# A change to a kernel

A Trainium2 kernel in raw Bass. Each change is traced through the code before it is run; then its result is given, and at the end why.

## The inputs

From the reference program:

~~~python
D_MODEL = 2048
BATCH = 1
SEQ = 256
DEPTH = 1
GRID_W = 64
CTX_LEN = 256
RWKV_HEADS = 16
RWKV_HEAD_DIM = 64
RWKV_WIDTH = RWKV_HEADS * RWKV_HEAD_DIM
DECAY_LORA = 96
ICL_LORA = 96
GATE_LORA = 64
RWKV_GN_EPS = 64e-5
GLA_HEADS = 4
GLA_KEY_DIM = 128
GLA_VAL_DIM = 256
GLA_QK_WIDTH = GLA_HEADS * GLA_KEY_DIM
GLA_V_WIDTH = GLA_HEADS * GLA_VAL_DIM
GLA_GATE_LORA = 16
GLA_TAU = 16.0
GLA_CHUNK = 64
GLA_NORM_EPS = 1e-5
D_FF_RAW = -(-8 * D_MODEL // 3)
D_FF = -(-D_FF_RAW // 256) * 256
NORM_EPS = 1e-6
RWKV_SPLITS = (RWKV_WIDTH, RWKV_WIDTH, RWKV_WIDTH, DECAY_LORA, DECAY_LORA, ICL_LORA, ICL_LORA, GATE_LORA)
GLA_SPLITS = (GLA_QK_WIDTH, GLA_QK_WIDTH, GLA_V_WIDTH, GLA_V_WIDTH, GLA_GATE_LORA, GLA_GATE_LORA)
RWKV_IN = sum(RWKV_SPLITS)
MIX_IN = RWKV_IN + sum(GLA_SPLITS)
N_IN = MIX_IN + 2 * D_MODEL
kernel_name = 'hybrid_rwkv7_gla_gated_dit_block'
~~~

The reference program's inputs, by name, type and shape:

~~~text
x: float32 [1, 256, 2048]
c: float32 [1, 2048]
ctx: float32 [1, 256, 2048]
c_ctx: float32 [2048]
ada_w: float32 [1, 2048, 12288]
ada_b: float32 [1, 12288]
norm_pre_mix: float32 [1, 2048]
norm_post_mix: float32 [1, 2048]
norm_pre_ffn: float32 [1, 2048]
norm_post_ffn: float32 [1, 2048]
w_in: float32 [1, 2048, 10720]
shift_mu: float32 [1, 3520]
rwkv_w0: float32 [1, 2, 1024]
rwkv_w2: float32 [1, 2, 96, 1024]
rwkv_a0: float32 [1, 2, 1024]
rwkv_a2: float32 [1, 2, 96, 1024]
rwkv_g2: float32 [1, 64, 1024]
rwkv_k_k: float32 [1, 1024]
rwkv_k_a: float32 [1, 1024]
rwkv_r_k: float32 [1, 16, 64]
rwkv_ln_g: float32 [1, 1024]
rwkv_ln_b: float32 [1, 1024]
w_rwkv_up: float32 [1, 1024, 2048]
gla_alpha_up: float32 [1, 2, 16, 512]
gla_alpha_b: float32 [1, 2, 512]
gla_norm_g: float32 [1, 1024]
w_gla_up: float32 [1, 1024, 2048]
w_out: float32 [1, 2048, 2048]
ffn_w_gate: float32 [1, 2048, 5632]
ffn_w_up: float32 [1, 2048, 5632]
ffn_w_down: float32 [1, 5632, 2048]
~~~

## The kernel

This version passes the check below. Parts that the changes do not touch are left out, as marked.

~~~python
import math
from contextlib import ExitStack
import concourse.bass as bass
from concourse import mybir
D = 2048
SEQ = 256
CTX = 256
GRID_W = 64
GRID_H = SEQ // GRID_W
RH, RD = 16, 64
RW = RH * RD
LORA = 96
GLORA = 64
GH, GK, GV = 4, 128, 256
GQW, GVW = GH * GK, GH * GV
GLR = 16
FF = 5632
P = 128
KT = D // P
TOK = CTX + SEQ
RWKV_IN = 3 * RW + 4 * LORA + GLORA
MIX_IN = RWKV_IN + 2 * GQW + 2 * GVW + 2 * GLR
PAIRS = RW // P
C = 64
NCH = TOK // C
NORM_EPS = 1e-6
# ... lines 27 to 47 left out
N_PX = 86
LORA_COLS = [3 * RW + LORA * n for n in range(5)]
LORA_TILES = [[(3 * RW + P * n, P)] for n in range(3)]
LORA_TILES += [[(3 * RW + 3 * P, RWKV_IN - 3 * RW - 3 * P), (RWKV_IN + 2 * GQW + 2 * GVW, 2 * GLR)]]
LORA_WIDE = [sum(w for _, w in tile) for tile in LORA_TILES]
def lora_rows(px, at, n):
    return px.rearrange("f p t -> (f p) t")[T_LORA * P + at:T_LORA * P + at + n, :]
RAW = 4
TILE = 2048
KH = 8
LATE = 2 * KT
LATE_N = 6 * KT - LATE
LATE_CW = 2048
LATE_FOLDS = LATE_N * P // LATE_CW
def b32(ap):
    return ap.bitcast(f32)
def hybrid_block(nc, A, out):
# ... lines 65 to 68 left out
    def sem(name):
        live.append(nc.alloc_semaphore(name=name))
        return live[-1]
# ... lines 72 to 86 left out
    px = dram("px_scratch", (N_PX, P, TOK))
# ... lines 88 to 93 left out
    def alloc(stack, name, shape, dt=f32):
        return stack.enter_context(nc.sbuf_tensor(name, shape, dt))
    def psum(stack, name, cols):
        cols = -(-cols // 512) * 512
        return stack.enter_context(nc.psum_tensor(name, [P, cols], f32))
    with top:
        ident = alloc(top, "ident", [P, P])
        ones = alloc(top, "ones", [P, P])
        head_ones = alloc(top, "head_ones", [P, P])
        prm = alloc(top, "prm", [P, PROWS * P])
        modv = alloc(top, "modv", [P, 6 * KT, 2])
# ... lines 105 to 108 left out
        def col(name, n=0, w=1):
            return prm[:, COL[name] + n:COL[name] + n + w]
        class Raw:
            def __init__(self, tag, slots):
                self.slots = slots
                self.landed = [nc.alloc_semaphore(name=f"{tag}_w_landed{n}") for n in range(RAW)]
# ... lines 115 to 134 left out
            def load(self, eng, src, m, t, shape):
                s = m % self.R
                if self.prefetched and isinstance(t, int) and t < self.R:
                    return
                if not (isinstance(t, int) and t < self.R):
                    lo = self.lo_odd if m % 2 else self.lo_even
                    eng.wait_ge(lo, halves(t, 1 - self.R // 2))
                w = shape[0] * shape[1]
                eng.dma_start(self.raw[:, s, 0:w].rearrange("p (k n) -> p k n", k=shape[0]), src)\
                   .then_inc(self.landed[s], 16)
            def load_beside(self, eng, sources, m, t):
                s, wide = m % self.R, sum(n for _, n in sources)
                eng.wait_ge(self.lo_odd if m % 2 else self.lo_even, halves(t, 1 - self.R // 2))
                at = 0
                for src, n in sources:
                    eng.dma_start(self.raw[:, s, 0:KT * wide].rearrange("p (k n) -> p k n", k=KT)[:, :, at:at + n], src)\
                       .then_inc(self.landed[s], 16)
                    at += n
# ... lines 153 to 157 left out
            def split_hi(self, act, m, t, w=TILE, extra=0):
                s = m % self.R
                act.wait_ge(self.landed[s], landings(t, self.landed_before + 16 * extra))
                if not (isinstance(t, int) and t < self.S):
                    act.wait_ge(self.used, t - self.S + 1)
                act.activation(self.hi[:, m % self.S, 0:w], self.raw[:, s, 0:w], ACT.Copy)\
                   .then_inc(self.hi_done, 1)
            def split_lo(self, eng, m, t, w=TILE):
                s = m % self.R
                eng.wait_ge(self.hi_done, t + 1)
                eng.tensor_tensor(self.lo[:, m % self.S, 0:w], self.raw[:, s, 0:w],
                                  b32(self.hi[:, m % self.S, 0:w]), ALU.subtract)\
                   .then_inc(self.lo_odd if m % 2 else self.lo_even, 1)
            def wait_split(self, pe, m, t):
                pe.wait_ge(self.lo_odd if m % 2 else self.lo_even, halves(t, 1))
        class Tile:
            def __init__(self, i, per, const):
                self.i, self.per, self.const = i, per, const
# ... lines 176 to 196 left out
        def mm3(pe, o, wh, wl, xh, xl, first, last):
            pe.matmul(o, wh, xh, start=first, stop=False)
            pe.matmul(o, wh, xl, start=False, stop=False)
            return pe.matmul(o, wl, xh, start=False, stop=last)
        def mm_wide(pe, o, wh, wl, x, k, first, last):
            both, hi = o.rearrange("p (a t) -> p a t", a=2), o[:, 0:SEQ]
# ... lines 203 to 207 left out
        ph_hx, ph_h = ExitStack(), ExitStack()
        tail_at = -(-nc.sbuf_base // 32) * 32
        with ph_hx:
# ... lines 211 to 220 stand in the diff
                raw.close()
                end_phase()
# ... lines 223 to 229 left out
def phase_inputs(nc, A, env):
    alloc, psum, sem, col = (env[k] for k in ("alloc", "psum", "sem", "col"))
    ident, ones, head_ones, prm, modv = (env[k] for k in ("ident", "ones", "head_ones", "prm", "modv"))
    h_hi, h_lo = env["h_hi"], env["h_lo"]
    one_minus_mu, half_mu, one_minus_ka = env["one_minus_mu"], env["half_mu"], env["one_minus_ka"]
    raw, siluc = env["raw"], env["siluc"]
# ... lines 236 to 251 left out
        q, at = COL[name], 0
# ... lines 253 to 256 left out
    s_const = sem("i_constants_made")
    s_prow = sem("i_param_rows_landed")
    s_prmT = sem("i_params_transposed")
    s_prm = sem("i_params_ready")
# ... lines 261 to 272 stand in the diff
    s_rowc = sem("i_ada_row_copied")
# ... lines 274 to 277 left out
    s_hh = sem("i_h_hi_ready")
    s_hl, s_hlo = sem("i_h_lo_even_ready"), sem("i_h_lo_odd_ready")
    ada = A["ada_w"].rearrange("a (k p) n -> p (a k) n", p=P)
    CW = 512
    PANELS = LATE * P // CW
    TILES = 4 * PANELS
    def panel(p):
        return p // 2 + PANELS // 2 * (p % 2)
    with ExitStack() as st:
        prow = alloc(st, "prow", [P, PROWS, P])
        xt = alloc(st, "xt", [P, 2, D])
        fm = alloc(st, "fm", [P, KT, TOK])
# ... lines 290 to 305 stand in the diff
            eng.tensor_tensor(h_lo[:, k, :], hbuf[:, k % 2, :], b32(h_hi[:, k, :]), ALU.subtract)\
               .then_inc(done_sem, 1)
        tokens = [(xt[:, 0], A["ctx"][0, 0:P, :]), (xt[:, 1], A["ctx"][0, P:2 * P, :]),
                  (x_rows[:, 0], A["x"][0, 0:P, :]), (x_rows[:, 1], A["x"][0, P:2 * P, :])]
        with nc.Block() as block:
# ... lines 311 to 333 left out
            def _(sp):
                for n, (to, src) in enumerate(tokens):
                    sp.dma_start(to, src).then_inc(s_xt[n], 16)
                for t in range(TILES):
                    if t >= RAW:
                        sp.wait_ge(s_used, t - RAW + 1)
# ... lines 340 to 345 stand in the diff
                    sp.dma_start(raw.slots[:, n].rearrange("p (k n) -> p k n", k=shape[0]), src)\
                      .then_inc(raw.landed[n], 16)
# ... lines 348 to 368 stand in the diff
                    for f in range(4):
# ... lines 370 to 381 stand in the diff
                for t in range(TILES):
                    p, q = t // 4, t % 4
                    pe.wait_ge(raw.landed[t % RAW], 16 * (t // RAW + 1))
                    for g in range(4):
# ... lines 386 to 430 stand in the diff
                dve.tensor_tensor(siluc[:].rearrange("p v k -> p (v k)"), c, sigc[:], ALU.mult)
# ... lines 432 to 438 stand in the diff
                dve.tensor_scalar(half_mu[:], mu, 0.5, None, ALU.mult)
                dve.tensor_scalar(one_minus_ka[:], col("rwkv_k_a", 0, PAIRS), -1.0, 1.0, ALU.mult, ALU.add)
                def row(p):
                    dve.wait_ge(s_used, 4 * p + 4)
                    if p >= 2:
                        dve.wait_ge(s_modp, p - 1)
                    dve.tensor_copy(rows[:, p % 2, :], p_row[p % 2][:]).then_inc(s_rowc, 1)
                def mod(p):
                    at = 4 * panel(p)
                    dve.wait_ge(s_modp, p + 1)
# ... lines 449 to 458 stand in the diff
                    dve.scalar_tensor_tensor(out=gain[:, at, :], in0=modv[:, KT + 4 * j:KT + 4 * j + 4, :], scalar=1.0,
# ... lines 460 to 466 stand in the diff
                        for v, lo in ((1, 0), (0, CTX)):
                            last = dve.tensor_scalar(hbuf[:, k % 2, lo:lo + CTX], fm[:, k, lo:lo + CTX],
                                                     gain[:, k, v:v + 1], modv[:, k, v:v + 1], ALU.mult, ALU.add)
# ... lines 470 to 488 stand in the diff
                    mod(2 * j + 1)
                    group(j)
# ... lines 491 to 497 left out
def phase_w_in(nc, A, env):
    alloc, psum, sem, Ring = (env[k] for k in ("alloc", "psum", "sem", "Ring"))
    h_hi, h_lo, px = env["h_hi"], env["h_lo"], env["px"]
# ... lines 501 to 517 stand in the diff
            for seg in W_IN_SEGMENTS:
                n = seg[1] // 2
# ... lines 520 to 523 left out
        def start(i, before):
            return isinstance(i, int) and i + before == 0
# ... lines 526 to 535 left out
        with nc.Block() as block:
            @block.sync
            def _(sp):
                def body(seg, i, before, prev):
                    for m in range(4):
# ... lines 541 to 544 left out
                        elif m < 3 and prev:
                            late.load(sp, prev[0], prev[1], 2 * m + 2, 2 * m + 4)
# ... lines 547 to 564 stand in the diff
                                  .rearrange("f p t -> p f t"), stage[:, g, :, toks(seg)]).then_inc(s_out[g], 16)
                def body(seg, i, before, prev):
                    for m in range(4):
                        ring.split_hi(act, m, tile_no(i, 4, m + 4 * before))
                        if m == 1 and not (isinstance(i, int) and i == 0):
# ... lines 570 to 583 stand in the diff
            def _(pool):
                def body(seg, i, before, prev):
# ... lines 586 to 603 stand in the diff
                            dve.wait_ge(s_evac, i * 2 + (2 * b + g))
                        dve.tensor_copy(low[:], both[:, :, SEQ:]).then_inc(s_low, 1)
                        dve.wait_ge(s_low, i * 2 + (2 * (wide_before(before) - back) + g + 1))
                        dve.tensor_tensor(stage[:, g, :, CTX:], both[:, :, 0:SEQ], low[:], ALU.add).then_inc(s_evac, 1)
                    else:
                        dve.tensor_copy(stage[:, g], both).then_inc(s_evac, 1)
                def body(seg, i, before, prev):
                    ring.split_lo(dve, 0, tile_no(i, 4, 4 * before))
                    if not (isinstance(i, int) and i == 0):
# ... lines 613 to 648 stand in the diff
                def body(seg, i, before, prev):
                    ts = slice(0, TOK)
                    for g in range(2):
                        if not start(i, before):
                            pe.wait_ge(s_evac, i * 2 + (2 * before + g - 1))
                        for q in range(2):
                            m = 2 * g + q
                            ring.wait_split(pe, m, tile_no(i, 4, m + 4 * before))
                            s = m % ring.S
                            for f in range(2):
                                o = pp[g][:, f * TOK:(f + 1) * TOK]
                                for k in range(KH):
                                    at = slice(k * 256 + f * P, k * 256 + (f + 1) * P)
                                    kk = KH * q + k
                                    if seg[2]:
                                        last = mm_wide(pe, o, ring.hi[:, s, at], ring.lo[:, s, at], h_x, kk, kk == 0,
                                                       kk == KT - 1)
                                        continue
# ... lines 667 to 689 stand in the diff
        alloc, sem = env["alloc"], env["sem"]
        self.w = A["ada_w"].rearrange("a (k p) n -> p (a k) n", p=P)
        self.c, self.acc = env["siluc"], env["late_acc"]
        self.raw = env["hx"][:].rearrange("p (a k) t -> p a (k t)", a=2)
        self.landed = [sem(f"late_ada_landed{n}") for n in range(2)]
        self.used = sem("late_ada_used")
        self.base, n = {}, 0
        for key, seg in enumerate(W_IN_SEGMENTS):
            self.base[key] = n
            n += len(LATE_STEPS[key]) * (seg[1] // 2)
    def steps(self, seg, i, lo, hi, back=0):
# ... lines 701 to 709 left out
    def load(self, eng, seg, i, lo, hi, back=0):
        for i, c, t, kk, cg in self.steps(seg, i, lo, hi, back):
            if not (isinstance(i, int) and t < 2):
                eng.wait_ge(self.used, i * c + (t - 1))
            at = LATE * P + cg * LATE_CW
            eng.dma_start(self.raw[:, t % 2], self.w[:, bass.ds(kk, 1), at:at + LATE_CW]
                          .rearrange("p k n -> p (k n)")).then_inc(self.landed[t % 2], 16)
    def accumulate(self, dve, seg, i, lo, hi):
        for i, c, t, kk, cg in self.steps(seg, i, lo, hi):
# ... lines 719 to 731 left out
    def __init__(self, stack, env, A):
        nc, alloc = env["nc"], env["alloc"]
        self.w = A["w_in"].rearrange("a (k p) n -> p (a k) n", p=P)
        self.hx, self.px, self.live = env["hx"], env["px"], env["live"]
        self.raw = alloc(stack, "gate_w", [P, 2, TILE])
        self.stage = alloc(stack, "gate_stage", [P, self.STAGES, SEQ])
        self.landed = [nc.alloc_semaphore(name=f"gate_w_landed{n}") for n in range(2)]
        self.used = nc.alloc_semaphore(name="gate_w_used")
        self.copied = nc.alloc_semaphore(name="gate_copied")
        self.stored = [nc.alloc_semaphore(name=f"gate_stored{n}") for n in range(self.STAGES)]
    def begin(self, first, tiles, banks):
        self.first, self.tiles, self.banks = first, tiles, banks
# ... lines 744 to 746 left out
    def load(self, eng, t):
        t += self.first
        if t >= 2:
            eng.wait_ge(self.used, t - 1)
        at = MIX_IN + P * t
        eng.dma_start(self.raw[:, t % 2].rearrange("p (k n) -> p k n", k=KT), self.w[:, :, at:at + P])\
           .then_inc(self.landed[t % 2], 16)
# ... lines 754 to 766 left out
        at = self.first + t
# ... lines 768 to 773 left out
        at = self.first + t
# ... lines 775 to 781 left out
    alloc, psum, sem, col, px = (env[k] for k in ("alloc", "psum", "sem", "col", "px"))
# ... lines 783 to 795 left out
    s_kx, s_sq, s_ss, s_mx, s_nrm = (sem(f"r_{n}") for n in
                                     ("k_scaled", "k_squared", "k_square_sums", "norm_floored", "norm_ready"))
# ... lines 798 to 836 left out
        gates = env["gates"].begin(GLA_GATES, 2 * KT - GLA_GATES - Gates.SCAN,
                      [psum(st, f"r_pg{n}", 512) for n in range(2)])
# ... lines 839 to 851 left out
                def load(j):
                    if j >= 2:
                        sp.wait_ge(s_mk, j - 1)
                        sp.wait_ge(s_nk, j - 1)
                        sp.wait_ge(s_nr, j - 1)
                    for n, t in enumerate((T_K, T_V)):
                        sp.dma_start(pad[:, j % 2, n, :, 1:SEQ + 1], px[t + j].rearrange("p (s t) -> p s t", s=2))\
                          .then_inc(s_in[j % 2], 16)
                    sp.dma_start(rpad[:, j % 2, 1:SEQ + 1], px[T_R + j, :, CTX:]).then_inc(s_in[j % 2], 16)
# ... lines 861 to 1069 left out
    alloc, psum, sem = (env[k] for k in ("alloc", "psum", "sem"))
# ... lines 1071 to 1099 left out
        xt = pair_of("xt", [U8, C])
# ... lines 1101 to 1105 left out
        S = pair_of("S", [U8, C])
# ... lines 1107 to 1112 left out
        gates = env["gates"].begin(2 * KT - Gates.SCAN, Gates.SCAN, [pb[1][:, 0:BANK]])
# ... lines 1114 to 1246 left out
                def turn(c, d, l, src):
                    dve.transpose(turned[d][:], src).then_inc(sm("turned", d), 1)
                    dve.wait_ge(sm("turned", d), c * GROW + (l + 1))
                    dve.tensor_tensor(quads(step[d][:]), quads(turned[d][:]), mask(LEVEL + l, d), ALU.mult)\
                       .then_inc(sm("step", d), 1)
# ... lines 1252 to 1595 left out
def phase_gla(nc, A, out, env):
    alloc, psum, sem, col, px = (env[k] for k in ("alloc", "psum", "sem", "col", "px"))
    ident, ones, yb_d = (env[k] for k in ("ident", "ones", "yb_d"))
    BT = SEQ // P
    LEVELS = 8
    VT = GVW // P
    ORDER = [(l, d) for l in range(LEVELS) for d in range(2)]
    (s_w, s_lx, s_q, s_k, s_v, s_g, s_zero, s_z, s_zc, s_abs, s_exp, s_ln, s_la, s_b, s_qp, s_kp, s_vp, s_vt, s_vtc,
     s_be, s_bx, s_kc, s_kt, s_ktc, s_S, s_Sc, s_qb, s_qbm, s_diff, s_e, s_Q, s_K, s_att, s_sel, s_sel2, s_o, s_oc,
     s_osq, s_oss, s_std, s_sqrt, s_rec, s_sig, s_silu, s_yb1, s_yb, s_st, s_v2, s_mask) = \
# ... lines 1606 to 1617 left out
    with ExitStack() as st:
# ... lines 1619 to 1632 left out
        B = [alloc(st, f"B{d}", [P, GH, TOK]) for d in range(2)]
# ... lines 1634 to 1639 stand in the diff
        K = alloc(st, "K", [P, 2, GH, SEQ])
# ... lines 1641 to 1644 left out
        pl = [psum(st, f"pl{n}", 512) for n in range(4)]
        po = [psum(st, f"po{n}", 512) for n in range(4)]
        s_lp, s_lc = sem("g_late_sums"), sem("g_late_modulation_ready")
# ... lines 1648 to 1653 stand in the diff
                sp.wait_ge(s_zero, 1)
                for d in range(2):
                    sp.dma_start(up[GLR * d:GLR * d + GLR, d, :], A["gla_alpha_up"][0, d]).then_inc(s_w, 16)
# ... lines 1657 to 1665 stand in the diff
                sp.dma_start(gr[:], rows(T_GG, VT, CTX)).then_inc(s_g, 16)
                for t in range(2, GLA_GATES):
# ... lines 1668 to 1763 left out
            def _(dve):
# ... lines 1765 to 1770 left out
                dve.tensor_reduce(fold[:], ident[:].rearrange("p (b j) -> p j b", j=32).unsqueeze(1)
                                  .broadcast_to([P, 4, 32, 4]), mybir.AxisListType.X, ALU.add).then_inc(s_fold, 1)
# ... lines 1773 to 1783 stand in the diff
                                             in0=zb[d][:].rearrange("p h t -> p (h t)"), scalar=0.0,
# ... lines 1785 to 1844 left out
                dve.reciprocal(rec, rec).then_inc(s_rec, 1)
# ... lines 1846 to 1852 left out
                for f in range(VT):
                    dve.wait_ge(s_yb1, f + 1)
# ... lines 1855 to 1867 stand in the diff
                    if n >= 4:
# ... lines 1869 to 1875 stand in the diff
                    if n < 4:
# ... lines 1877 to 1943 left out
                for h in range(GH):
                    pe.wait_ge(s_osq, h + 1)
                    for f in range(2):
# ... lines 1947 to 1953 stand in the diff
    return p[:].rearrange("p (f a t) -> p f a t", f=2, a=2)[:, :, part]
# ... lines 1955 to 1964 left out
    psum, sem, Ring, col, ident, ones = (env[k] for k in ("psum", "sem", "Ring", "col", "ident", "ones"))
    tile_no, bodies, mm_wide, modv, px = (env[k] for k in ("tile_no", "bodies", "mm_wide", "modv", "px"))
    post_d, head_ones, row_d = (env[k] for k in ("post_d", "head_ones", "row_d"))
    s_pin, s_mean, s_cen, s_sq, s_var, s_ve, s_sqrt, s_rec, s_spread, s_gn, s_aff, s_b, s_y, s_pick = \
# ... lines 1969 to 1974 left out
    s_gcol, s_gcst, s_row, s_x, s_o, s_osq, s_og, s_ms_sum, s_ms, s_std, s_r, s_x1, s_x1sq, s_diag, s_T, s_hb, s_hhi, s_hlo = (sem(f"o_{n}") for n in (
            "gain_columns", "gain_rows_stored", "gain_row_landed", "x_landed", "out_ready", "out_squared", "out_gained",
            "squares_added", "mean_squares", "std", "rstd", "x1_ready", "x1_squared", "diagonals", "h_transposed", "h_ready", "h_hi",
            "h_lo"))
# ... lines 1979 to 1992 left out
    sq = place("b_sq", 80, [P, PAIRS, SEQ])
    post = place("b_post", 88, [P, 2 * PAIRS, SEQ])
    gated = place("m_gated", 104, [P, KT, SEQ])
    low = place("m_low", 120, [P, 2, SEQ])
    gate = place("m_gate", 122, [P, 2, 2, SEQ])
    work = place("m_work", 126, [P, 2, 2, SEQ])
    row = place("o_gain_row", 64, [P, D])
# ... lines 2000 to 2005 left out
    stage = place("f_stage", 130, [P, 2, SEQ])
    x = place("o_x", 132, [P, 2, D])
    hb = place("o_h", 148, [P, 2, 2, SEQ])
    junk = place("o_junk", 152, [P, 512])
    junk_x = place("o_junk_x", 82, [P, 512])
    diag = place("o_diag", 154, [P, 2, P])
# ... lines 2012 to 2016 left out
    stat = place("o_stat", 81, [P, 4, 5])
# ... lines 2018 to 2026 left out
        ring = Ring(st, "m", raw, 0, parts=(slots, m_lo_ring))
# ... lines 2028 to 2493 left out
                def turn(p, b):
                    if p >= 4:
                        pe.wait_ge(s_hb, 2 * p - 6)
                    for f in range(2):
                        k = 2 * p + f
                        at = f * SEQ + b * P
                        last = pe.matmul(pT[p % 4][:, at:at + P], x[:, b, k * P:(k + 1) * P], diag[:, b, :],
                                         start=True, stop=True)
                    if b:
                        last.then_inc(s_T, 1)
# ... lines 2504 to 2574 left out
    alloc, end_phase = env["alloc"], env["end_phase"]
    tail_at, gates = env["tail_at"], env["gates"]
# ... lines 2577 to 2582 left out
        raw = env["Raw"]("t", place("t_w_raw", -32, [P, RAW, TILE]))
# ... lines 2584 to 2627 left out
def kernel(**inputs):
# ... lines 2629 to 2632 left out
    arrays, A = {}, {}
    for name in _INS:
        a = np.ascontiguousarray(inputs[name])
        arrays[f"in_{name}"] = a
        A[name] = nc.dram_tensor(f"in_{name}", a.shape, mybir.dt.from_np(a.dtype), kind="ExternalInput").ap()
    for name, a in consts().items():
        arrays[name] = a
        A[name] = nc.dram_tensor(name, a.shape, f32, kind="ExternalInput").ap()
# ... lines 2641 to 2644 left out
~~~

## The check

Each version is built for the chip and then run in the instruction-level simulator with its race detector on. The run must end, and the outputs must be finite and agree with the reference within bounds. A version can fail by a data race, a semaphore race, a deadlock, NaN or inf, wrong values, a read of memory that it has not written, or a refusal by the build. The simulator fills memory that was never written with NaN and refuses most reads of bytes that still belong to an earlier tile. The race detector takes semaphore waits and drains, with what follows from them, as order. Queue order serves between TensorE's matmuls and transposes, except in the row-tile case below; on another engine it does not order a compute instruction's write after an earlier compute instruction's read, whatever the distance. It also counts as data races, when nothing orders them, two engines on one PSUM bank and 32-partition quadrant, reads included; two matmuls from different row tiles of one tiling mode into one bank and quadrant; and two Pool instructions in which different Q7 cores both read or both write the same 16 partitions, the cores being counted from each operand's start partition. A wait on an engine's compute instruction covers its earlier compute instructions. Most reads of SBUF or PSUM bytes last written under another tensor's name are refused, padding included.

## Change 1, to the kernel above

~~~diff
--- before.py
+++ after.py
@@ -211,10 +211,12 @@
             hx = alloc(ph_hx, "h_of_x", [P, KT, SEQ])
             late_sum = alloc(ph_hx, "late_sum", [P, LATE_N * P // 32])
             with ph_h:
-                late_acc = alloc(ph_h, "late_acc", [P, LATE_N * P])
                 h_pair = alloc(ph_h, "h", [P, 2, KT, TOK], f32r)
                 h_hi, h_lo = h_pair[:, 0], h_pair[:, 1]
                 raw = Raw("h", alloc(ph_h, "h_w_raw", [P, RAW, TILE]))
+                late_at = nc.sbuf_base + 4 * (2 * RAW * TILE + 2 * SEQ)
+                late_acc = nc.alloc_sbuf_tensor_at("late_acc", [P, LATE_N * P], f32, offset=late_at)
+                early = EarlyLora(ph_h, locals(), A)
                 phase_inputs(nc, A, locals())
                 end_phase()
                 phase_w_in(nc, A, locals())
@@ -261,12 +263,14 @@
     s_xt = [sem(f"i_tokens_landed{n}") for n in range(4)]
     s_xT = sem("i_tokens_transposed")
     s_fm = sem("i_tokens_evacuated")
-    s_sq = sem("i_squares_ready")
-    s_ss = sem("i_square_sums_added")
-    s_ssall = sem("i_square_sums_ready")
+    s_sq = sem("i_squares_summed")
+    s_ms = sem("i_mean_squares_ready")
     s_std = sem("i_std_ready")
     s_rstd = sem("i_rstd_ready")
-    s_nrm = sem("i_normalised")
+    s_diag = sem("i_diagonals_ready")
+    s_ew = [sem(f"i_early_w_landed{n}") for n in range(2)]
+    s_ehi, s_elo, s_eused = sem("i_early_w_hi"), sem("i_early_w_lo"), sem("i_early_w_used")
+    early = env["early"]
     s_sig = sem("i_c_sigmoid")
     s_sc = sem("i_c_silu")
     s_used = sem("i_ada_tile_used")
@@ -290,16 +294,18 @@
         c_cols = alloc(st, "c_cols", [P, KT, 32])
         sigc = alloc(st, "sigc", [P, 2 * KT])
         sel = alloc(st, "sel", [P, 2])
-        sq = env["late_acc"][:].rearrange("p (k t) -> p k t", k=KT)
         x_rows = env["hx"][:].rearrange("p k t -> p (k t)").rearrange("p (n d) -> p n d", n=2)
-        rstd = alloc(st, "rstd", [P, TOK])
+        stat = alloc(st, "i_stat", [P, 2, 4])
+        diag = alloc(st, "i_diag", [P, 4, P])
         hbuf = alloc(st, "hbuf", [P, 2, TOK])
         rows = alloc(st, "ada_rows", [P, 2, CW])
         gain = alloc(st, "gain", [P, KT, 2])
         p_row = [psum(st, f"p_row{n}", CW) for n in range(2)]
         p_col = psum(st, "p_col", 512)
-        p_xT = [psum(st, f"p_xT{n}", TOK) for n in range(2)]
-        p_ss = psum(st, "p_ss", TOK)
+        p_xT = early.banks[2:4]
+        e_n = early.WIDE * KT // early.GROUPS
+        e_raw = [xt[:, n, 0:e_n] for n in range(2)]
+        junk = fm[:].rearrange("p k t -> p (k t)")
         def low(eng, k, done_sem):
             eng.wait_ge(s_h, k + 1)
             eng.wait_ge(s_hh, k + 1)
@@ -340,6 +346,13 @@
                     at = panel(t // 4) * CW
                     sp.dma_start(raw.slots[:, t % RAW].rearrange("p (k n) -> p k n", k=4),
                                  ada[:, 4 * (t % 4):4 * (t % 4) + 4, at:at + CW]).then_inc(raw.landed[t % RAW], 16)
+                    if t % 8 == 7:
+                        j = t // 8
+                        if j == 0:
+                            sp.wait_ge(s_xT, 16)
+                        if j >= 2:
+                            sp.wait_ge(s_elo, j - 1)
+                        early.load(sp, e_raw[j % 2], j, s_ew[j % 2])
                 sources, shape = first_w_in(A)
                 for n, src in enumerate(sources):
                     sp.wait_ge(s_used, TILES - RAW + 1 + n)
@@ -348,21 +361,25 @@
             @block.tensor
             def _(pe):
                 pe.wait_ge(s_const, 3)
-                def turn(n):
-                    pe.wait_ge(s_xt[n], 16)
-                    for g in range(4):
-                        b = 4 * n + g
-                        if b >= 2:
-                            pe.wait_ge(s_fm, b - 1)
-                        for f in range(4):
-                            last = pe.transpose(p_xT[b % 2][:, f * P:(f + 1) * P],
-                                                tokens[n][0][:, (4 * g + f) * P:(4 * g + f + 1) * P], ident[:])
-                        last.then_inc(s_xT, 1)
-                def square_sums(q):
-                    pe.wait_ge(s_sq, q + 1)
-                    for k in range(4 * q, 4 * q + 4):
-                        last = pe.matmul(p_ss[:], ones[:], sq[:, k, :], start=k == 0, stop=k == KT - 1)
-                    last.then_inc(s_ss, 1)
+                def turn(b):
+                    g, n = b // 4, b % 4
+                    if b >= 2:
+                        pe.wait_ge(s_fm, b - 1)
+                    for f in range(4):
+                        last = pe.matmul(p_xT[b % 2][:, f * P:(f + 1) * P],
+                                         tokens[n][0][:, (4 * g + f) * P:(4 * g + f + 1) * P], diag[:, n, :],
+                                         start=True, stop=True)
+                    last.then_inc(s_xT, 1)
+                def early_product(j, o):
+                    if o == 0:
+                        pe.wait_ge(s_elo, j + 1)
+                        pe.wait_ge(s_fm, 16)
+                        pe.wait_ge(s_hh, 4 * j + 4)
+                        pe.wait_ge(s_hl, 2 * j + 2)
+                        pe.wait_ge(s_hlo, 2 * j + 2)
+                    last = early.multiply(pe, j, o)
+                    if o == 3:
+                        last.then_inc(s_eused, 1)
                 def columns(p):
                     pe.wait_ge(s_rowc, p + 1)
                     pe.wait_ge(s_modc, p)
@@ -370,12 +387,13 @@
                         last = pe.matmul(p_col[:, 2 * f:2 * f + 2], rows[:, p % 2, f * P:(f + 1) * P], sel[:],
                                          start=True, stop=True)
                     last.then_inc(s_modp, 1)
-                turn(0)
                 pe.wait_ge(s_prow, 16 * len(pieces))
                 for r in range(PROWS):
                     last = pe.transpose(p_col[:, r * P:(r + 1) * P], prow[:, r, :], ident[:])
                 last.then_inc(s_prmT, 1)
-                turn(1)
+                pe.wait_ge(s_diag, 4)
+                for b in range(4):
+                    turn(b)
                 pe.wait_ge(s_const, 10)
                 pe.wait_ge(s_prm, 1)
                 pe.wait_ge(s_sc, 1)
@@ -386,45 +404,60 @@
                         last = pe.matmul(p_row[p % 2][32 * g:32 * g + 32, :], c_cols[:, 4 * q + g, :],
                                          raw.slots[:, t % RAW, g * CW:(g + 1) * CW], start=q == 0, stop=q == 3)
                     last.then_inc(s_used, 1)
-                    if t < 2:
-                        turn(2 + t)
-                    if 4 <= t < 8:
-                        square_sums(t - 4)
+                    if t < 4:
+                        for b in range(4 + 3 * t, 7 + 3 * t):
+                            turn(b)
                     if q == 0 and p:
                         columns(p - 1)
+                    if t >= 12 and t % 8 >= 4 and t < TILES - 2:
+                        early_product(t // 8 - 1, t % 4)
                 columns(PANELS - 1)
+                for o in (2, 3):
+                    early_product(PANELS // 2 - 2, o)
             @block.scalar
             def _(act):
                 act.wait_ge(s_const, 1)
                 for tile, row, n, w, src in pieces:
                     act.dma_start(prow[row:row + n, tile, 0:w], src).then_inc(s_prow, 16)
+                for n in range(4):
+                    act.wait_ge(s_xt[n], 16)
+                    act.activation(junk[:, n * D:(n + 1) * D], tokens[n][0], ACT.Square, accum_out=stat[:, 0, n:n + 1])\
+                       .then_inc(s_sq, 1)
+                act.wait_ge(s_ms, 1)
+                act.activation(stat[:, 1, :], stat[:, 1, :], ACT.Sqrt).then_inc(s_std, 1)
                 act.wait_ge(s_prm, 1)
                 act.activation(sigc[:], prm[:, COL["c"]:COL["c"] + 2 * KT], ACT.Sigmoid).then_inc(s_sig, 1)
-                act.wait_ge(s_fm, 16)
-                for q in range(4):
-                    act.activation(sq[:, 4 * q:4 * q + 4, :], fm[:, 4 * q:4 * q + 4, :], ACT.Square).then_inc(s_sq, 1)
-                act.wait_ge(s_ssall, 1)
-                act.activation(rstd[:], rstd[:], ACT.Sqrt).then_inc(s_std, 1)
                 for k in range(KT):
                     if k % 4 == 0:
-                        act.wait_ge(s_nrm, k // 4 + 1)
+                        act.wait_ge(s_fm, k + 4)
                         act.wait_ge(s_gain, k // 4 + 1)
                     for v, lo in ((1, 0), (0, CTX)):
                         last = act.activation(h_hi[:, k, lo:lo + CTX], fm[:, k, lo:lo + CTX], ACT.Identity,
                                               bias=modv[:, k, v:v + 1], scale=gain[:, k, v:v + 1])
                     last.then_inc(s_hh, 1)
+                    if k % 4 == 3:
+                        j = k // 4
+                        act.wait_ge(s_ew[j % 2], 32 * (j // 2 + 1))
+                        if j >= 2:
+                            act.wait_ge(s_eused, j - 1)
+                        act.activation(early.hi[:, j % 2], e_raw[j % 2], ACT.Copy).then_inc(s_ehi, 1)
             @block.vector
             def _(dve):
                 def evac(b):
+                    g, n = b // 4, b % 4
                     dve.wait_ge(s_xT, b + 1)
-                    dve.tensor_copy(fm[:, 4 * (b % 4):4 * (b % 4) + 4, (b // 4) * P:(b // 4 + 1) * P],
+                    dve.tensor_copy(fm[:, 4 * g:4 * g + 4, n * P:(n + 1) * P],
                                     p_xT[b % 2][:].rearrange("p (f t) -> p f t", f=4)).then_inc(s_fm, 1)
-                for b in range(4):
-                    evac(b)
                 dve.wait_ge(s_prmT, 1)
                 dve.tensor_copy(prm[:], p_col[:, 0:PROWS * P]).then_inc(s_prm, 1)
-                for b in range(4, 6):
-                    evac(b)
+                dve.wait_ge(s_sq, 4)
+                dve.tensor_scalar(stat[:, 1, :], stat[:, 0, :], 1.0 / D, NORM_EPS, ALU.mult, ALU.add).then_inc(s_ms, 1)
+                dve.wait_ge(s_std, 1)
+                dve.reciprocal(stat[:, 1, :], stat[:, 1, :]).then_inc(s_rstd, 1)
+                dve.wait_ge(s_rstd, 1)
+                dve.wait_ge(s_const, 3)
+                for n in range(4):
+                    dve.tensor_scalar(diag[:, n, :], ident[:], stat[:, 1, n:n + 1], None, ALU.mult).then_inc(s_diag, 1)
                 dve.wait_ge(s_prm, 1)
                 dve.wait_ge(s_sig, 1)
                 c = prm[:, COL["c"]:COL["c"] + 2 * KT]
@@ -432,7 +465,7 @@
                 dve.wait_ge(s_const, 4)
                 dve.tensor_tensor(c_cols[:, :, 0:2].rearrange("p k v -> p v k"), c.rearrange("p (v k) -> p v k", v=2),
                                   sigc[:].rearrange("p (v k) -> p v k", v=2), ALU.mult).then_inc(s_sc, 1)
-                for b in range(6, 16):
+                for b in range(16):
                     evac(b)
                 mu = prm[:, COL["mu"]:COL["mu"] + 29]
                 dve.tensor_scalar(one_minus_mu[:], mu, -1.0, 1.0, ALU.mult, ALU.add)
@@ -449,10 +482,6 @@
                     dve.tensor_tensor(modv[:, at:at + 4, :], p_col[:, 0:8].rearrange("p (f v) -> p f v", v=2),
                                       col("ada_b", at, 4).unsqueeze(2).broadcast_to([P, 4, 2]), ALU.add)\
                        .then_inc(s_modc, 1)
-                def normalised(j):
-                    at = slice(4 * j, 4 * j + 4)
-                    dve.tensor_tensor(fm[:, at, :], fm[:, at, :], rstd[:].unsqueeze(1).broadcast_to([P, 4, TOK]),
-                                      ALU.mult).then_inc(s_nrm, 1)
                 def group(j):
                     dve.wait_ge(s_modc, 2 * j + 2)
                     at = slice(4 * j, 4 * j + 4)
@@ -460,7 +489,7 @@
                                              in1=col("norm_pre_mix", 4 * j, 4).unsqueeze(2).broadcast_to([P, 4, 2]),
                                              op0=ALU.add, op1=ALU.mult).then_inc(s_gain, 1)
                     dve.wait_ge(s_gain, j + 1)
-                    dve.wait_ge(s_nrm, j + 1)
+                    dve.wait_ge(s_fm, 16)
                     for k in range(4 * j, 4 * j + 4):
                         if k >= 2:
                             dve.wait_ge(s_hlo if k % 2 else s_hl, k // 2)
@@ -470,19 +499,10 @@
                         last.then_inc(s_h, 1)
                         if k % 2 == 0:
                             low(dve, k, s_hl)
-                row(0)
-                mod(0)
-                dve.wait_ge(s_ss, 4)
-                dve.tensor_scalar(rstd[:], p_ss[:], 1.0 / D, NORM_EPS, ALU.mult, ALU.add).then_inc(s_ssall, 1)
-                row(1)
-                dve.wait_ge(s_std, 1)
-                dve.reciprocal(rstd[:], rstd[:]).then_inc(s_rstd, 1)
-                dve.wait_ge(s_rstd, 1)
-                normalised(0)
-                mod(1)
-                group(0)
-                for j in range(1, 4):
-                    normalised(j)
+                    dve.wait_ge(s_ehi, j + 1)
+                    dve.tensor_tensor(early.lo[:, j % 2], e_raw[j % 2], b32(early.hi[:, j % 2]), ALU.subtract)\
+                       .then_inc(s_elo, 1)
+                for j in range(4):
                     row(2 * j)
                     mod(2 * j)
                     row(2 * j + 1)
@@ -501,17 +521,18 @@
     tile_no, bodies, mm3, mm_wide = (env[k] for k in ("tile_no", "bodies", "mm3", "mm_wide"))
     h_x = env["h_pair"][:, :, :, CTX:]
     s_low, s_hx = sem("w_in_low_half_copied"), sem("w_in_h_of_x_rejoined")
-    s_flip, s_fold = sem("w_in_late_transposed"), sem("w_in_late_folded")
-    hx, late_acc, late_sum = env["hx"], env["late_acc"], env["late_sum"]
+    s_early, s_ecopy = sem("w_in_lora_made"), sem("w_in_lora_copied")
+    hx, early = env["hx"], env["early"]
     s_evac = sem("w_in_group_copied")
     s_out = [sem(f"w_in_group_stored{g}") for g in range(2)]
     w = A["w_in"].rearrange("a (k p) n -> p (a k) n", p=P)
     n_bodies = sum(s[1] for s in W_IN_SEGMENTS) // 2
     with ExitStack() as st:
         ring = Ring(st, "p", env["raw"], LATE * P // 512 * 4)
-        stage = alloc(st, "stage", [P, 2, 2, TOK])
+        low = alloc(st, "p_low", [P, 2, SEQ])
+        assert nc.sbuf_base == env["late_at"]
+        stage = nc.alloc_sbuf_tensor_at("stage", [P, 2, 2, TOK], f32, offset=env["late_at"] + 4 * LATE_N * P)
         late = LateModulation(st, env, A)
-        low = alloc(st, "p_low", [P, 2, SEQ])
         pp = [psum(st, f"p_in{g}", 2 * TOK) for g in range(2)]
         def segments(eng, body):
             before, prev = 0, None
@@ -547,18 +568,12 @@
                         elif m == 3:
                             late.load(sp, seg, i, 0, 2)
                 segments(sp, body)
-                for n, tile in enumerate(LORA_TILES):
-                    t = 4 * n_bodies + n
-                    ring.load_beside(sp, [(w[:, :, c:c + wide], wide) for c, wide in tile], t, t)
             @block.scalar
             def _(act):
                 def store_lora(n):
-                    act.wait_ge(s_evac, 2 * n_bodies + n + 1)
-                    act.dma_start(lora_rows(px, P * n, LORA_WIDE[n]), stage[0:LORA_WIDE[n], n % 2, 0, :])\
+                    act.wait_ge(s_ecopy, n + 1)
+                    act.dma_start(lora_rows(px, P * n, LORA_WIDE[n]), stage[0:LORA_WIDE[n], n % 2, n // 2, :])\
                        .then_inc(s_out[n % 2], 16)
-                def split_lora(n):
-                    t = 4 * n_bodies + n
-                    ring.split_hi(act, t, t, KT * LORA_WIDE[n], len(LORA_TILES[n]) - 1)
                 def store(seg, i, before, g, back=0):
                     act.wait_ge(s_evac, i * 2 + (2 * (before - back) + g + 1))
                     act.dma_start(px[bass.ds(i * 4 + (seg[3] + 2 * g - 4 * back), 2), :, toks(seg)]
@@ -570,14 +585,12 @@
                             store(seg, i, before, 1, 1)
                         elif m == 1 and prev:
                             store(*prev, 1)
+                    if start(i, before):
+                        for n in range(4):
+                            store_lora(n)
                     store(seg, i, before, 0)
                 last = segments(act, body)
-                for n in range(3):
-                    split_lora(n)
                 store(*last, 1)
-                split_lora(3)
-                for n in range(4):
-                    store_lora(n)
                 for g in range(2):
                     act.wait_ge(s_out[g], 16 * (n_bodies + 2))
             @block.gpsimd
@@ -586,18 +599,14 @@
                     for m in (1, 3):
                         ring.split_lo(pool, m, tile_no(i, 4, m + 4 * before))
                 segments(pool, body)
-                for n in (1, 3):
-                    t = 4 * n_bodies + n
-                    ring.split_lo(pool, t, t, KT * LORA_WIDE[n])
-                pool.wait_ge(s_fold, LATE_FOLDS)
+                pool.wait_ge(late.used, len(LATE_ORDER))
                 pool.tensor_tensor(hx[:, KH:], b32(h_hi)[:, KH:, CTX:], b32(h_lo)[:, KH:, CTX:], ALU.add).then_inc(s_hx, 1)
             @block.vector
             def _(dve):
                 def copy(seg, i, before, g, back=0):
                     b = before - back
                     dve.wait_ge(ring.used, i * 4 + (4 * b + 2 * g + 2))
-                    if not start(i, b):
-                        dve.wait_ge(s_out[g], i * 16 + 16 * b)
+                    dve.wait_ge(s_out[g], i * 16 + (16 * b + 32))
                     both = pp[g][:].rearrange("p (f t) -> p f t", f=2)
                     if seg[2]:
                         if g or not start(i, b):
@@ -613,36 +622,22 @@
                         copy(seg, i, before, 1, 1)
                     elif prev:
                         copy(*prev, 1)
-                    late.accumulate(dve, seg, i, 0, 4)
+                    late.accumulate(dve, seg, i, 0, 2)
+                    if start(i, before):
+                        for n, wide in enumerate(LORA_WIDE):
+                            dve.wait_ge(s_early, n + 1)
+                            dve.tensor_copy(stage[0:wide, n % 2, n // 2, :], early.banks[n][0:wide, 0:TOK])\
+                               .then_inc(s_ecopy, 1)
+                    late.accumulate(dve, seg, i, 2, 4)
                     ring.split_lo(dve, 2, tile_no(i, 4, 2 + 4 * before))
+                    if isinstance(i, int) and i + before == n_bodies - 1:
+                        dve.wait_ge(late.used, len(LATE_ORDER))
+                        dve.tensor_tensor(hx[:, 0:KH], b32(h_hi)[:, 0:KH, CTX:], b32(h_lo)[:, 0:KH, CTX:], ALU.add)\
+                           .then_inc(s_hx, 1)
                     copy(seg, i, before, 0)
                     late.accumulate(dve, seg, i, 4, 8)
-                def fold(n):
-                    dve.wait_ge(late.used, len(LATE_ORDER))
-                    if n >= 2:
-                        dve.wait_ge(s_fold, n - 1)
-                    dve.transpose(late.raw[:, n % 2], late_acc[:, n * LATE_CW:(n + 1) * LATE_CW]).then_inc(s_flip, 1)
-                    dve.wait_ge(s_flip, n + 1)
-                    w_f = LATE_CW // 32
-                    dve.tensor_reduce(late_sum[:, n * w_f:(n + 1) * w_f],
-                                      late.raw[:, n % 2].rearrange("p (b i) -> p b i", i=32),
-                                      mybir.AxisListType.X, ALU.add).then_inc(s_fold, 1)
                 last = segments(dve, body)
-                for n in (0, 2):
-                    t = 4 * n_bodies + n
-                    ring.split_lo(dve, t, t, KT * LORA_WIDE[n])
                 copy(*last, 1)
-                for n, wide in enumerate(LORA_WIDE):
-                    if n < LATE_FOLDS // 2:
-                        fold(2 * n)
-                        fold(2 * n + 1)
-                    if n == LATE_FOLDS // 2:
-                        dve.wait_ge(s_fold, LATE_FOLDS)
-                        dve.tensor_tensor(hx[:, 0:KH], b32(h_hi)[:, 0:KH, CTX:], b32(h_lo)[:, 0:KH, CTX:], ALU.add)\
-                           .then_inc(s_hx, 1)
-                    dve.wait_ge(ring.used, 4 * n_bodies + n + 1)
-                    dve.wait_ge(s_out[n % 2], 16 * (n_bodies + n // 2))
-                    dve.tensor_copy(stage[0:wide, n % 2, 0, :], pp[n % 2][0:wide, 0:TOK]).then_inc(s_evac, 1)
                 dve.wait_ge(s_hx, 2)
             @block.tensor
             def _(pe):
@@ -667,23 +662,43 @@
                                     last = mm3(pe, o, ring.hi[:, s, at], ring.lo[:, s, at], h_hi[:, kk, ts],
                                                h_lo[:, kk, ts], kk == 0, kk == KT - 1)
                             last.then_inc(ring.used, 1)
+                for n in range(len(LORA_TILES)):
+                    early.multiply(pe, early.GROUPS - 1, n).then_inc(s_early, 1)
                 segments(pe, body)
-                for n, wide in enumerate(LORA_WIDE):
-                    t = 4 * n_bodies + n
-                    pe.wait_ge(s_evac, 2 * n_bodies + n - 1)
-                    ring.wait_split(pe, t, t)
-                    for k in range(KT):
-                        at = slice(k * wide, (k + 1) * wide)
-                        last = mm3(pe, pp[n % 2][0:wide, 0:TOK], ring.hi[:, t % ring.S, at],
-                                   ring.lo[:, t % ring.S, at], h_hi[:, k, :], h_lo[:, k, :], k == 0, k == KT - 1)
-                    last.then_inc(ring.used, 1)
-LATE_STEPS = {0: [(1, 0, 0, cg) for cg in range(2)],
+LATE_STEPS = {0: [(1, 0, 0, cg) for cg in range(3)],
               1: [(2, 2 + dk, 0, cg) for dk in range(2) for cg in range(4)],
-              2: [(0, 0, 0, cg) for cg in (2, 3)],
+              2: [(0, k, 0, 3) for k in range(2)],
               3: [(2, 10 + dk, 0, cg) for dk in range(2) for cg in range(4)],
-              4: [(0, 1, 1, 2)]}
+              4: []}
 LATE_ORDER = [(k0 + per * i, cg + step * i) for n, seg in enumerate(W_IN_SEGMENTS) for i in range(seg[1] // 2)
               for per, k0, step, cg in LATE_STEPS[n]]
+class EarlyLora:
+    GROUPS = 4
+    WIDE = sum(LORA_WIDE)
+    def __init__(self, stack, env, A):
+        nc, psum, at = env["nc"], env["psum"], env["late_at"]
+        self.w = A["w_in"].rearrange("a (k p) n -> p (a k) n", p=P)
+        self.mm3, self.h_hi, self.h_lo = env["mm3"], env["h_hi"], env["h_lo"]
+        n = self.WIDE * KT // self.GROUPS
+        assert n <= LATE_CW
+        parts = nc.alloc_sbuf_tensor_at("early_w", [P, 2, 2, LATE_CW], f32r, offset=at)
+        self.hi, self.lo = parts[:, :, 0, 0:n], parts[:, :, 1, 0:n]
+        self.banks = [psum(stack, f"p_early{o}", TOK) for o in range(len(LORA_TILES))]
+    def load(self, eng, raw, j, landed):
+        k4 = KT // self.GROUPS
+        to = raw.rearrange("p (k n) -> p k n", k=k4)
+        at = 0
+        for c, wide in ((LORA_COLS[0], RWKV_IN - LORA_COLS[0]), (RWKV_IN + 2 * GQW + 2 * GVW, 2 * GLR)):
+            eng.dma_start(to[:, :, at:at + wide], self.w[:, k4 * j:k4 * j + k4, c:c + wide]).then_inc(landed, 16)
+            at += wide
+    def multiply(self, pe, j, o):
+        k4 = KT // self.GROUPS
+        for k in range(k4):
+            at = slice(k * self.WIDE + P * o, k * self.WIDE + P * o + LORA_WIDE[o])
+            kk = k4 * j + k
+            last = self.mm3(pe, self.banks[o][0:LORA_WIDE[o], 0:TOK], self.hi[:, j % 2, at], self.lo[:, j % 2, at],
+                            self.h_hi[:, kk, :], self.h_lo[:, kk, :], kk == 0, kk == KT - 1)
+        return last
 class LateModulation:
     def __init__(self, st, env, A):
         assert sorted(LATE_ORDER) == [(k, cg) for k in range(KT) for cg in range(LATE_N * P // LATE_CW)]
@@ -1634,6 +1649,7 @@
         kc = alloc(st, "kc", [P, GH, CTX])
         kct = alloc(st, "kct", [P, GH, BT, P])
         S = [alloc(st, f"g_S{d}", [P, GH, GV]) for d in range(2)]
+        assert nc.sbuf_base == env["late_at"]
         qb = [alloc(st, f"qb{d}", [P, GH, SEQ]) for d in range(2)]
         E = alloc(st, "E", [P, 2, GH, SEQ])
         Q = alloc(st, "Q", [P, 2, GH, SEQ])
@@ -1648,6 +1664,8 @@
         gates = env["gates"].begin(0, GLA_GATES, po)
         fold = alloc(st, "late_fold", [P, 4, 32])
         s_fold = sem("g_late_fold_made")
+        s_flip, s_flat = sem("g_late_transposed"), sem("g_late_folded")
+        late_acc, late_sum = env["late_acc"], env["late_sum"]
         with nc.Block() as block:
             @block.sync
             def _(sp):
@@ -1657,9 +1675,9 @@
                 sp.dma_start(lx[:], lora_rows(px, RWKV_IN - 3 * RW, 2 * GLR)).then_inc(s_lx, 16)
                 def rows(t0, n, lo):
                     return px[t0:t0 + n, :, lo:].rearrange("f p t -> p f t")
+                gates.load(sp, 0)
                 sp.dma_start(kr[:], rows(T_GK, GH, 0)).then_inc(s_k, 16)
                 sp.dma_start(vr[:], rows(T_GV, VT, 0)).then_inc(s_v, 16)
-                gates.load(sp, 0)
                 gates.load(sp, 1)
                 sp.dma_start(qr[:], rows(T_GQ, GH, CTX)).then_inc(s_q, 16)
                 sp.dma_start(gm[:], A["gla_masks"]).then_inc(s_mask, 16)
@@ -1773,11 +1791,16 @@
                 done(dve.memset(keep[:], 1.0))
                 done(dve.memset(keep[:].rearrange("p h (s t) -> p (h s) t", s=2)[:, :, 0:1], 0.0))
                 done(dve.memset(one[:], 1.0))
-                dve.wait_ge(s_lp, 1)
-                for c in range(4):
-                    q4 = slice(32 * c, 32 * c + 32)
-                    dve.tensor_tensor(env["modv"][q4, LATE:, 0], po[0][q4, c * LATE_N:(c + 1) * LATE_N],
-                                      col("ada_b", LATE, LATE_N)[q4], ALU.add).then_inc(s_lc, 1)
+                for n in range(LATE_FOLDS):
+                    if n >= 2:
+                        dve.wait_ge(s_flat, n - 1)
+                    flipped = B[n % 2][:].rearrange("p h t -> p (h t)")
+                    dve.transpose(flipped, late_acc[:, n * LATE_CW:(n + 1) * LATE_CW]).then_inc(s_flip, 1)
+                    dve.wait_ge(s_flip, n + 1)
+                    w_f = LATE_CW // 32
+                    dve.tensor_reduce(late_sum[:, n * w_f:(n + 1) * w_f], flipped.rearrange("p (b i) -> p b i", i=32),
+                                      mybir.AxisListType.X, ALU.add).then_inc(s_flat, 1)
+                dve.wait_ge(s_flat, LATE_FOLDS)
                 for d in range(2):
                     dve.wait_ge(s_ln, d + 1)
                     dve.scalar_tensor_tensor(out=zb[d][:].rearrange("p h t -> p (h t)"),
@@ -1855,13 +1878,14 @@
                     dve.tensor_tensor(vp[:, f, :].rearrange("p (r c) -> p r c", c=GRID_W),
                                       o[:, f, :].rearrange("p (c r) -> p r c", r=GRID_H),
                                       gr[:, f, :].rearrange("p (r c) -> p r c", c=GRID_W), ALU.mult).then_inc(s_yb, 1)
+                dve.wait_ge(s_lp, 1)
+                for c in range(4):
+                    q4 = slice(32 * c, 32 * c + 32)
+                    dve.tensor_tensor(env["modv"][q4, LATE:, 0], pl[0][q4, c * LATE_N:(c + 1) * LATE_N],
+                                      col("ada_b", LATE, LATE_N)[q4], ALU.add).then_inc(s_lc, 1)
+                dve.wait_ge(s_lc, 4)
             @block.tensor
             def _(pe):
-                pe.wait_ge(s_fold, 1)
-                for c in range(4):
-                    last = pe.matmul(po[0][:, c * LATE_N:(c + 1) * LATE_N], fold[:].rearrange("p c j -> p (c j)"),
-                                     env["late_sum"][:].rearrange("p (n c) -> p c n", c=4)[:, c], start=True, stop=True)
-                last.then_inc(s_lp, 1)
                 pe.wait_ge(s_w, 32)
                 pe.wait_ge(s_lx, 16)
                 for n in range(2 * GH):
@@ -1869,7 +1893,6 @@
                         pe.wait_ge(s_zc, n - 3)
                     pe.matmul(pl[n % 4][:], up[:, n // GH, (n % GH) * P:(n % GH + 1) * P], lx[:], start=True, stop=True)\
                       .then_inc(s_z, 1)
-                pe.wait_ge(s_lc, 4)
                 gates.multiply(pe, 0, 16)
                 pe.wait_ge(s_v, 16)
                 for n in range(2 * VT * BT // 4):
@@ -1947,7 +1970,15 @@
                         last = pe.matmul(pl[h][:, 0:SEQ], ones[:], osq[:, 2 * h + f, :], start=f == 0, stop=f == 1)
                     last.then_inc(s_oss, 1)
                 pe.wait_ge(s_oc, VT // 2)
-                gates.multiply(pe, 112 + 7 * len(ORDER), 64)
+                gates.multiply(pe, 112 + 7 * len(ORDER), 16)
+                pe.wait_ge(s_fold, 1)
+                pe.wait_ge(s_flat, LATE_FOLDS)
+                pe.wait_ge(s_std, GH)
+                for c in range(4):
+                    last = pe.matmul(pl[0][:, c * LATE_N:(c + 1) * LATE_N], fold[:].rearrange("p c j -> p (c j)"),
+                                     late_sum[:].rearrange("p (n c) -> p c n", c=4)[:, c], start=True, stop=True)
+                last.then_inc(s_lp, 1)
+                gates.multiply(pe, 112 + 7 * len(ORDER) + 16, 48)
 def weights(t):
     return t[0, :, :].rearrange("(k p) n -> p k n", p=P)
 def two_banks(p, part):
~~~

### Trace

1. Hunks, in order.
 - Allocation: `late_acc` and `early_w` go to the fixed offset `late_at`, and `EarlyLora` takes four PSUM banks on `ph_h`.
 - `phase_inputs`: new semaphores, `stat`, `diag`, `junk` over `fm`, `e_raw` over `xt`, and `p_xT` as `early.banks[2:4]`. SP loads early weights, PE turns through `diag` and multiplies early groups, ACT squares with `accum_out` and splits hi, DVE splits lo. The normalise pass goes.
 - `phase_w_in`: `low` and `stage` move, the lora tiles at the end go, lora copies and stores move into the first body, and the folds go. `LATE_STEPS` is new, and `hx` is rejoined in the last body.
 - `phase_gla`: an assert on `late_at`, folds through `B`, late sums in `pl[0]` at the end, `gates.load(sp, 0)` earlier, and `multiply` split 16+48.

2. Does `phase_inputs` reach `late_at`? The offset is 4*(16384+512) = 67584 bytes past its base. Its tensors: `prow` at most 2048 (its transposes fit 512 columns), `xt` 16384, `fm` 32768, `c_cols` 2048, `diag` 2048, `hbuf` 4096, `rows` 4096, and about 320 of small ones. The sum is about 63.8 thousand, below 67584, so `early_w` is clear of them.

3. PSUM: `phase_inputs` has 2 `p_row` + 1 `p_col` + 4 early = 7 banks. `phase_w_in` has `pp` at 2 banks each, 4, + 4 early = 8. Both fit.

4. Squares: ACT writes `junk[:, n * D:(n + 1) * D]`, 4*2048 = 8192 = KT*TOK, inside `fm`. Can `evac` overwrite it unordered? DVE runs `dve.wait_ge(s_sq, 4)` before any `evac`. `stat[:, 0]` has all four columns written before `s_ms`. Square root and reciprocal in place follow `s_ms` and `s_std`; `diag` follows `s_rstd` and `s_const` 3.

5. Turns: `turn(0..3)` follow `s_diag` 4, which implies every `s_xt`. Bank b%2 is guarded by `s_fm` b-1. Inside the loop, t=0 gives b 4,5,6; t=1 gives 7..9; t=3 gives 13..15. All sixteen are covered. The product is token block transposed times the diagonal, so it gives the scaled transpose, in fp32. DVE runs all 16 `evac` before `row(0)`, and PE needs `s_rowc` only at t=4. No cycle there.

6. Early loads: j=0 at t=7 after `s_xT` 16, so `xt` has been read by PE; ACT's squares precede that through `s_diag`. j=1 is at t=15, later on the same queue. j=2 (t=23) waits `s_elo` 1 and j=3 (t=31) waits `s_elo` 2, and lo waits hi, so both readers are done. Each load adds 32 to `s_ew[j % 2]`, and ACT waits 32 then 64. The Trainium skill's DMA page says only the full count proves landing; the second pair starts only after the first 32 was met, so no partial counts mix.

7. Deadlock around early products? `early_product(j, o)`: t=12..15 is j=0, 20..23 is j=1, 28,29 is j=2, then o=2,3 after the last columns. At t=12 `s_elo` 1 needs `group(0)`, which needs `s_modc` 2, hence `columns(1)`, done at t=8. At t=20 `columns(4)` needs `row(4)`, which follows `group(1)` and elo(1); these need `columns(3)` at t=16 and the j=1 load, which SP can issue after `s_used` 12. At t=28 `columns(6)` needs `group(2)`, with `s_eused` 1 from t=15 and load j=2 free at `s_used` 20. hi for j=3 needs `s_eused` 2, from t=23. All advance.

8. Early accumulation: WIDE is 128*3+96 = 480, so n = 1920 within 2048. The 448 columns plus 32 at 448 give tile o=3 the range 384..480, as `LORA_TILES` has it. `start` at kk=0, `stop` at 15. Banks 2 and 3 served as `p_xT`; `s_fm` 16 is waited first. Group 3 runs at the start of `phase_w_in`, after the phase end.

9. `early_w` overlays `late_acc`: can accumulation destroy group 3's weights? Slot 1 is floats 4096..8191, that is cg 2 and 3. The first body accumulates cg 0,1, then DVE waits `s_early` up to 4, then accumulates cg 2. PE's read is closed.

10. Coverage of `LATE_ORDER`: the old table implies 2,4,1,3,2 bodies. New: seg 0 gives k 0,1 with cg 0..2; seg 2 gives k 0,1 with cg 3; segs 1 and 3 give k 2..15. The total is 64. cg 3 first appears in seg 1 at i=0, exactly where cg 2 and 3 first appeared before; the initialising lines are left out.

11. Lora stores: `s_out[g]` gets 32 from n=0,2 or 1,3. `copy` waits 16*b+32, so the first copy follows both stores; the end asks 16*(n_bodies+2). ACT does its four splits before `store_lora`, so DVE is not starved. DVE's `accumulate(2, 4)` needs SP's next body, whose tile-0 wait is satisfied by the finished lo. `stage` sits 32 KiB past `late_at`, with nothing visibly allocated over it.

12. The hx rejoin needs `isinstance(i, int) and i + before == n_bodies - 1`. i=0 of each segment is plainly static, from the `prev` branches; whether i=1 of the last two-body segment is static lies in `bodies`, left out. Otherwise `s_hx` 2 would hang. Seg 4 has no late steps, so `late.used` 64 is reached by then.

13. Asserts: the ring must hold 64 KiB; its slot lines are left out, as are several `phase_gla` allocations. If so, the SBUF sum equals the old one: `late_acc`, `stage` and `low` are merely reordered.

14. GLA: `qb`, `E`, `Q`, `K` take 8 KiB each, exactly `late_acc`'s 32 KiB. DVE transposes it first and waits `s_flat` 4 before the `zb` instructions that lead to decay sums, so printed dependencies put later writers after. `flipped` slot reuse waits `s_flat` n-1. `pl[0]` is rewritten after `s_std` 4, the named consumer of the square sums. DVE reads it after `s_lp`, while PE goes on in `po`, other banks. The removed `s_lc` wait guarded `po[0]`, no longer used for this. 224+16+48 = 288, as before.

15. No printed line yields a fault. The riskiest access is `late_acc` over `early_w` slot 1, closed by `dve.wait_ge(s_early, n + 1)` before cg 2. What remains open is the asserts and the static last body, both in left-out lines. A pass is expected.

Verdict before the run: it passes the check (chance of passing: 73 in 100).

### Result

The version passed the check. It also gave the right result on a Trainium2 chip.

## Why change 1 passed

A near version failed with a data race:

~~~text
RaceCondition: Single-core race (core 0)
WRITE(late_acc_49) without proper synchronization with prior op READ(early_w_hi_50) which is PE instruction #373, but this WRITE is only synchronized with PE instructions through #371.
Prior Instruction I-1963 :  PE Matmult out=[dt.float32@p_early0_set:[[512, 128], [1, 512]]] in=[dt.float32r@h_set+14336:[[16384, 128], [1, 512]], dt.float32r@early_w_hi_50_set+1920:[[3840, 128], [1, 128]]] start_tensor_calc=False stop_tensor_calc=False tile_size=(128, 128) tile_position=(0, 0) 
[cut]
~~~

From that version to this one:

~~~diff
--- before.py
+++ after.py
@@ -623,5 +623,5 @@
                     elif prev:
                         copy(*prev, 1)
-                    late.accumulate(dve, seg, i, 0, 4)
+                    late.accumulate(dve, seg, i, 0, 2)
                     if start(i, before):
                         for n, wide in enumerate(LORA_WIDE):
@@ -629,4 +629,5 @@
                             dve.tensor_copy(stage[0:wide, n % 2, n // 2, :], early.banks[n][0:wide, 0:TOK])\
                                .then_inc(s_ecopy, 1)
+                    late.accumulate(dve, seg, i, 2, 4)
                     ring.split_lo(dve, 2, tile_no(i, 4, 2 + 4 * before))
                     if isinstance(i, int) and i + before == n_bodies - 1:
@@ -680,6 +681,7 @@
         self.mm3, self.h_hi, self.h_lo = env["mm3"], env["h_hi"], env["h_lo"]
         n = self.WIDE * KT // self.GROUPS
-        self.hi = nc.alloc_sbuf_tensor_at("early_w_hi", [P, 2, n], f32r, offset=at)
-        self.lo = nc.alloc_sbuf_tensor_at("early_w_lo", [P, 2, n], f32r, offset=at + 4 * LATE_CW * 2)
+        assert n <= LATE_CW
+        parts = nc.alloc_sbuf_tensor_at("early_w", [P, 2, 2, LATE_CW], f32r, offset=at)
+        self.hi, self.lo = parts[:, :, 0, 0:n], parts[:, :, 1, 0:n]
         self.banks = [psum(stack, f"p_early{o}", TOK) for o in range(len(LORA_TILES))]
     def load(self, eng, raw, j, landed):
~~~

The tightest place is the fixed-offset overlay: `late_acc` shares its bytes with the early weights while PE still multiplies group 3 at the start of `phase_w_in`. Group 3 uses slot `j % 2` = 1.

In the passing layout `[P, 2, 2, LATE_CW]`, slot 1 spans floats 4096 to 8191, which are column groups 2 and 3. `late.accumulate(dve, seg, i, 0, 2)` writes only groups 0 and 1. Group 2 follows `dve.wait_ge(s_early, n + 1)`, which has counted all four PE products.

The near version strode hi by n = 1920, so hi slot 1 was floats 1920 to 3839, inside groups 0 and 1. Lo slot 1 was floats 6016 to 7935, entering group 2. Its `accumulate(0, 4)` ran all three groups before any `s_early` wait.

The message shows exactly this read: `early_w_hi_50_set+1920` with `h_set+14336`, the low part of k = 12, group 3's first. The writer is `late_acc`; its column group is not named, and group 0 is likely, since floats 1920 to 2047 lie in it.

The rule, from the check and the message, is that a write after another engine's read needs a wait covering that read. Either half of the fix alone is not run.

The trace in hindsight. The forecast was right. Step 9 decided it: slot 1 recounts to floats 4096 to 8191, and cg 2 comes after the `s_early` waits. It leaves out that slot 0's last reader, group 2, ended in `phase_inputs`. Step 10's 64 entries and step 14's 288 also recount. Steps 10, 12, 13 and 14 leaned on left-out lines: the initialising of `late_acc`, whether the last body is static, the ring's allocation behind the asserts, and the reader of the square sums. The pass settles these for this version: the asserts held, and `s_hx` reached 2.

To carry over. When an accumulator is laid over a double-buffered weight tensor still being read, compute each slot's range from its real stride and check that every write before the wait on the reader falls in the other slot, and that the other slot's last reader is already ordered before that write.
